# A change to a kernel

A Trainium2 kernel in Tile. Each change is traced through the code before it is run; then its result is given, and at the end why.

## The inputs

From the reference program:

~~~python
D_MODEL = 1024
BATCH = 1
SEQ = 1024
DEPTH = 2
D_MIX = D_MODEL
N_MIXERS = 4
D_GROUP = D_MIX // N_MIXERS
MLA_HEADS = 4
MLA_Q_RANK = D_MODEL // 4
MLA_KV_RANK = D_MODEL // 8
MLA_NOPE = 64
MLA_ROPE = 32
MLA_V = D_GROUP // MLA_HEADS
ROPE_THETA = 10000.0
CONV_WIDTH = 3
CONV_CH = D_GROUP
POOL_WINDOWS = (2, 4, 8, 16)
POOL_GROUPS = len(POOL_WINDOWS)
POOL_CH = D_GROUP // POOL_GROUPS
SWA_HEADS = 4
SWA_KV_HEADS = 2
SWA_HEAD_DIM = D_GROUP // SWA_HEADS
SWA_WINDOW = 128
BLOCK = 128
D_FF = -(-8 * D_MODEL // (3 * 256)) * 256
RMS_EPS = 1e-6
IN_SPLITS = (MLA_Q_RANK, MLA_KV_RANK, MLA_ROPE,
             CONV_CH, CONV_CH, CONV_CH,
             D_GROUP,
             SWA_HEADS * SWA_HEAD_DIM,
             SWA_KV_HEADS * SWA_HEAD_DIM,
             SWA_KV_HEADS * SWA_HEAD_DIM)
D_IN = sum(IN_SPLITS)
kernel_name = "hybrid_parallel_mla_conv_pool_swa"
_drawn_inputs = setup_inputs
def setup_inputs(seed: int = 0) -> dict:
    key = jax.random.key(seed)
    ks = jax.random.split(key, 17)
    f32 = jnp.float32
    def dense(k, shape, fan_in):
        return jax.random.normal(k, shape, f32) * fan_in ** -0.5
    def gain(k, shape):
        return 1.0 + 0.05 * jax.random.normal(k, shape, f32)
    return {
        "x": jax.random.normal(ks[0], (BATCH, SEQ, D_MODEL), f32),
        "attn_norm": gain(ks[1], (DEPTH, D_MODEL)),
        "w_in": dense(ks[2], (DEPTH, D_MODEL, D_IN), D_MODEL),
        "mla_q_norm": gain(ks[3], (DEPTH, MLA_Q_RANK)),
        "w_uq": dense(ks[4], (DEPTH, MLA_Q_RANK, MLA_HEADS * (MLA_NOPE + MLA_ROPE)), MLA_Q_RANK),
        "mla_kv_norm": gain(ks[5], (DEPTH, MLA_KV_RANK)),
        "w_ukv": dense(ks[6], (DEPTH, MLA_KV_RANK, MLA_HEADS * (MLA_NOPE + MLA_V)), MLA_KV_RANK),
        "conv_w": dense(ks[7], (DEPTH, CONV_WIDTH, CONV_CH), CONV_WIDTH),
        "pool_w": dense(ks[8], (DEPTH, POOL_GROUPS, POOL_CH, POOL_CH), POOL_CH),
        "pool_scale": gain(ks[9], (DEPTH, D_GROUP)),
        "swa_sinks": 0.5 * jax.random.normal(ks[10], (DEPTH, SWA_HEADS), f32),
        "mix_norm": gain(ks[11], (DEPTH, D_MIX)),
        "w_o": dense(ks[12], (DEPTH, D_MIX, D_MODEL), D_MIX),
        "ffn_norm": gain(ks[13], (DEPTH, D_MODEL)),
        "w_gate_up": dense(ks[14], (DEPTH, D_MODEL, 2 * D_FF), D_MODEL),
        "w_down": dense(ks[15], (DEPTH, D_FF, D_MODEL), D_FF),
        "final_norm": gain(ks[16], (D_MODEL,)),
    }
def setup_inputs(seed=0):
    import zlib
    import numpy as np
    out = dict(_drawn_inputs(seed))
    spreads = {}
    factors = {'mla_q_norm': 2.682}
    for name, (base, spread) in spreads.items():
        noise = np.random.default_rng([zlib.crc32(name.encode()), seed]).standard_normal(out[name].shape)
        drawn = base * np.exp(spread * noise) if base else spread * noise
        out[name] = __import__('jax').numpy.asarray(drawn.astype(out[name].dtype))
    for name, factor in factors.items():
        out[name] = (out[name] * factor).astype(out[name].dtype)
    return out
~~~

## The kernel

This version passes the check below. Parts that the changes do not touch are left out, as marked.

~~~python
import math
from collections import deque
from contextlib import ExitStack
import numpy as np
import concourse.bass as bass
import concourse.tile as tile
from concourse import mybir
from concourse._compat import with_exitstack
F32 = mybir.dt.float32
F32R = mybir.dt.float32r
AF = mybir.ActivationFunctionType
ALU = mybir.AluOpType
AX = mybir.AxisListType
P = 128
D = 1024
S = 1024
L = 2
HT = 512
NK = D // P
DFF = 2816
NFF = DFF // P
HEADS = 4
EPS = 1e-6
NEG = -1e30
POOL_W = (2, 4, 8, 16)
B11, B21, B22, N1, N2, T3, T4, B12 = range(8)
HALVES = (1, 0)
OUT_PARTS = tuple((d, t) for d in range(NK) for t in HALVES)
N_U = 47
NSP = 3
NG = NFF // 2
NPL = 3
PC_ATTN, PC_FFN, PC_MIX, PC_QN, PC_KVN, PC_CONV, PC_PS, PC_SINK = 0, 8, 16, 24, 26, 27, 33, 35
PC_N = 39
CC_ID, CC_E, CC_TRI, CC_SWA, CC_FIX, CC_INVW = 0, 128, 256, 768, 1792, 1824
CC_N = 1826
class Slots:
    def __init__(self, pool, n):
        self.pool = pool
        self.places = deque(range(n))
        self.halves = {F32: deque(), F32R: deque()}
        self.cur = [None] * n
        self.dt = [None] * n
    def pair(self, dt):
        i = self.places.popleft()
        self.cur[i] = self.pool.tile([P, 2, HT], dt, name=f"u{i}", tag=f"u{i}", bufs=1)
        self.dt[i] = dt
        return 2 * i
    def half(self, dt):
        h = self.halves[dt]
        if h:
            return h.popleft()
        i = self.pair(dt)
        h.append(i + 1)
        return i
    def free(self, i):
        h = self.halves[self.dt[i // 2]]
        if i ^ 1 in h:
            h.remove(i ^ 1)
            self.places.append(i // 2)
        else:
            h.append(i)
    def free_pair(self, i):
        self.places.append(i // 2)
class View:
    def __init__(self, slots, dt):
        self.s, self.dt = slots, dt
        self.free, self.free_pair = slots.free, slots.free_pair
    def half(self):
        return self.s.half(self.dt)
    def pair(self):
        return self.s.pair(self.dt)
    def ap(self, i):
        assert self.s.dt[i // 2] == self.dt
        return self.s.cur[i // 2][:, i % 2, :]
    def ap2(self, i):
        assert self.s.dt[i // 2] == self.dt and i % 2 == 0
        return self.s.cur[i // 2].rearrange("p a b -> p (a b)")
@with_exitstack
def trunk_kernel(ctx: ExitStack, tc: tile.TileContext, ins, out):
    nc = tc.nc
    act, dve, pe, pool, sp = nc.scalar, nc.vector, nc.tensor, nc.gpsimd, nc.sync
    cpool = ctx.enter_context(tc.tile_pool(name="const", bufs=1))
    wpool = ctx.enter_context(tc.tile_pool(name="w", bufs=2))
    tpool = ctx.enter_context(tc.tile_pool(name="tmp", bufs=6))
    spool = ctx.enter_context(tc.tile_pool(name="small", bufs=16))
    psum = ctx.enter_context(tc.tile_pool(name="ps", bufs=1, space=bass.MemoryType.PSUM))
    dpool = ctx.enter_context(tc.tile_pool(name="dram", bufs=1, space=bass.MemoryType.DRAM))
    slots = Slots(ctx.enter_context(tc.tile_pool(name="slots", bufs=1)), N_U)
    R, F = View(slots, F32R), View(slots, F32)
    def rd(ap):
        return ap.bitcast(F32)
    par = cpool.tile([P, L * PC_N + NK], F32, name="par")
    pool.dma_start(par, ins["params"])
    cst = cpool.tile([P, CC_N], F32, name="cst")
    ident = cst[:, CC_ID : CC_ID + P]
    ones = cpool.tile([P, P], F32, name="ones")
    dve.memset(ones, 1.0)
    ones_r = cpool.tile([P, P], F32R, name="ones_r")
    dve.tensor_copy(ones_r, ones)
    e_r = cpool.tile([P, P], F32R, name="e_r")
    nsink = cpool.tile([P, L * 4], F32, name="nsink")
    nffn = cpool.tile([P, L * NK], F32, name="nffn")
    act.preload_act_table_set("natural_log_exp_and_others")
    xs = dpool.tile([NK, P, S], F32, name="xs")
    xp = dpool.tile([NSP, P, S], F32, name="xp")
    xr = dpool.tile([NK, P, S], F32, name="xr")
    ad = [dpool.tile([P, NG * HT], F32, name=f"ad{n}") for n in range(7)]
    qd = dpool.tile([4, P, NK // 2 * NG * P], F32, name="qd")
    def dn_sums(l):
        n = HT // 2
        for c in range(0, NK // 2 * NG * P, n):
# ... lines 113 to 117 left out
            b11, b12, b21, b22 = (v[:, k] for k in range(4))
            for k, (o, u) in enumerate(((b22, b21), (b21, b11), (b11, b22), (b12, b11))):
                pool.tensor_tensor(out=o, in0=o, in1=u, op=ALU.add)
                if k % 2:
                    yield
            sp.dma_start(qd[:, :, cols].rearrange("b p n -> p b n"), v)
            F.free_pair(i)
    PS_BUFS = {"mm": 2, "s": 3, "t": 2, "pv": 1}
# ... lines 126 to 133 left out
    def ps(tag):
        if tag in turns:
            turns[tag].rotate(-1)
            tag = turns[tag][-1]
        return psum.tile([P, HT], F32, name=f"ps_{tag}", tag=tag, bufs=PS_BUFS[tag])
    def tmp(tag="te"):
        return tpool.tile([P, HT], F32, name=tag, tag=tag, bufs={"te": 2, "tn": 3, "tp": 3}[tag])
    def small(n):
        return spool.tile([P, n], F32, name=f"sm{n}", tag=f"sm{n}", bufs=16 if n < 16 else 2)
    ring = deque()
    def ring_next():
        if len(ring) == 2:
            ring_drop()
        ring.append((R.pair(), R.pair()))
        return ring[-1]
    def ring_drop():
        for i in ring.popleft():
            R.free_pair(i)
    def weights(src, n):
        if n > 2 * P:
            s = F.pair()
            raw = F.ap2(s)
            sp.dma_start(raw[:, :n], src)
            hi, lo = (R.ap2(i) for i in ring_next())
            F.free_pair(s)
        else:
            raw = wpool.tile([P, 2 * P], F32, name="vraw", tag="vraw")
            sp.dma_start(raw[:, :n], src)
            hi = wpool.tile([P, 2 * P], F32R, name="vhi", tag="vhi")
            lo = wpool.tile([P, 2 * P], F32R, name="vlo", tag="vlo")
        act.copy(hi[:, :n], raw[:, :n])
        dve.tensor_tensor(out=lo[:, :n], in0=raw[:, :n], in1=rd(hi[:, :n]), op=ALU.subtract)
        return hi, lo
    def rope_weights(l):
        s = F.half()
        raw = F.ap(s)
        sp.dma_start(raw, ins["w_kr"][l])
        w = R.ap2(ring_next()[0])
        F.free(s)
        rv = raw.rearrange("p (k c) -> p k c", k=NK)
        wv = w.rearrange("p (k h c) -> p k h c", k=NK, h=2)
        act.copy(wv[:, :, 0], rv)
        dve.tensor_tensor(out=wv[:, :, 1], in0=rv, in1=rd(wv[:, :, 0]), op=ALU.subtract)
        return w
    stream, fetched = deque(), deque()
    def expect(f, *args):
        stream.append((f, args))
    def expect_layer(l):
        for m in (2, 3, 0, 4, 5, 6, 1, 13, 14, 10, 11, 12, None, 7, 8, 9):
            if m is None:
                expect(rope_weights, l)
            else:
                expect(weights, ins["w_in"][l, m], 2 * HT)
        for d in range(NK):
            expect(weights, ins["w_o"][l, d, :, 2 * P :], 6 * P)
    def ahead():
        if stream and not fetched:
            f, args = stream.popleft()
            fetched.append(f(*args))
    def take():
        ahead()
        return fetched.popleft()
    def weights_slots(src, m, n):
        s = F.pair()
        raw = F.ap2(s)
        sp.dma_start(raw[:, : m * n].rearrange("p (m n) -> p m n", m=m), src)
        h, l = R.pair(), R.pair()
        F.free_pair(s)
        hi, lo = R.ap2(h)[:, : m * n], R.ap2(l)[:, : m * n]
        act.copy(hi, raw[:, : m * n])
        dve.tensor_tensor(out=lo, in0=raw[:, : m * n], in1=rd(hi), op=ALU.subtract)
        return h, l
    def mm3(o, terms, start=True, stop=True, again=False):
        n = len(terms)
        for k, (wh, wl, rh, rl) in enumerate(terms):
            for i, (w, r) in enumerate(((wh, rh), (wh, rl), (wl, rh))):
                pe.matmul(
                    o,
                    w,
                    r,
                    start=start and k == 0 and i == 0,
                    stop=stop and k == n - 1 and i == 2,
                    skip_group_check=again,
                )
    def split(hi, lo, f, gain=None):
        if gain is None:
            act.copy(hi, f)
            dve.tensor_tensor(out=lo, in0=f, in1=rd(hi), op=ALU.subtract)
        else:
            act.activation(hi, f, AF.Copy, scale=gain)
            dve.scalar_tensor_tensor(
                out=lo, in0=f, scalar=gain, in1=rd(hi), op0=ALU.mult, op1=ALU.subtract
            )
    def half_split(f, gain=None):
        h, l = R.half(), R.half()
        split(R.ap(h), R.ap(l), f, gain)
        return h, l
    whole = slice(0, HT)
    class SumSq:
        def __init__(self, n):
            self.n = n
            self.acc = [None, None]
            self.done = {}
            self.hl = {}
        def add(self, t, f, cols=whole):
            e = EPS * self.n / P
            m = self.done[t, cols.start] = self.done.get((t, cols.start), 0) + 1
            if self.acc[t] is None:
                self.acc[t] = F.half()
            a = F.ap(self.acc[t])[:, cols]
            if m == 1:
                act.activation(a, f, AF.Square)
                if self.n == P:
                    dve.tensor_scalar(out=a, in0=a, scalar1=e, scalar2=None, op0=ALU.add)
                return
            q = tmp("tn")[:, cols]
            act.activation(q, f, AF.Square)
            if m == self.n // P:
                dve.scalar_tensor_tensor(
                    out=a, in0=q, scalar=e, in1=a, op0=ALU.add, op1=ALU.add
                )
            else:
                dve.tensor_tensor(out=a, in0=a, in1=q, op=ALU.add)
        def parts(self, t, eng=pool):
            a, (h, lo) = F.ap(self.acc[t]), (R.half(), R.half())
            self.hl[t] = h, lo
            act.copy(R.ap(h), a)
            eng.tensor_tensor(out=R.ap(lo), in0=a, in1=rd(R.ap(h)), op=ALU.subtract)
        def rnorm(self, t, cols=whole, tag="t"):
            a, n = F.ap(self.acc[t])[:, cols], self.n
            p = ps(tag)[:, cols]
            if t in self.hl:
                for i, s in enumerate(self.hl[t]):
                    pe.matmul(p, ones_r, R.ap(s), start=i == 0, stop=i == 1)
                    R.free(s)
            else:
                pe.matmul(p, ones, a, start=True, stop=True)
            r0, q = tmp("tn")[:, cols], tmp("tn")[:, cols]
            act.activation(r0, p, AF.Ln, scale=1.0 / n)
            act.activation(r0, r0, AF.Exp, scale=-0.5)
            act.activation(q, r0, AF.Square)
            dve.scalar_tensor_tensor(
                out=q, in0=p, scalar=-0.5 / n, in1=q, op0=ALU.mult, op1=ALU.mult
            )
            dve.scalar_tensor_tensor(out=a, in0=q, scalar=1.5, in1=r0, op0=ALU.add, op1=ALU.mult)
            return self.acc[t]
    def mul_to(o, a, b):
        dve.tensor_tensor(out=o, in0=a, in1=b, op=ALU.mult)
    def pcol(l, c, rows=slice(0, P)):
        return par[rows, l * PC_N + c : l * PC_N + c + 1]
    hd = slice(0, 64)
    tl = slice(64, 128)
    x_in = ins["xT"]
    ss = SumSq(D)
    hh = [[None, None] for _ in range(NK)]
    xf = [[None, None] for _ in range(NK)]
    ratt = [None, None]
    def enter(t):
        for k in range(NK):
            s = xf[k][t] = F.half()
            sp.dma_start(F.ap(s), x_in[k, :, t * HT : (t + 1) * HT])
            hh[k][t] = half_split(F.ap(s), pcol(0, PC_ATTN + k))
    def enter_norm(t):
        for k in range(NK):
            ss.add(t, F.ap(xf[k][t]))
            F.free(xf[k][t])
        ratt[t] = ss.rnorm(t)
    def finish(x, t, cols):
        for d in range(NK):
            a = F.ap(x[d][t])[:, cols]
            g = par[:, L * PC_N + d : L * PC_N + d + 1]
            dve.scalar_tensor_tensor(
                out=a, in0=a, scalar=g, in1=F.ap(ratt[t])[:, cols], op0=ALU.mult, op1=ALU.mult
            )
            o = out[d, :, t * HT : (t + 1) * HT]
            sp.dma_start(o[:, cols], a)
    last_silu = None
    for l in range(L):
# ... lines 312 to 329 left out
        def project():
            w = take()
            pp = [proj(w, t) for t in range(2)]
            ahead()
            return pp
        def r_of(t):
            return F.ap(ratt[t])
        y = {}
        def ytiles(g):
            y[g] = [[F.half() for _ in range(2)] for _ in range(2)]
# ... lines 340 to 411 left out
        def swa_unit(g, i):
# ... lines 413 to 492 left out
            if i % 2:
                pyv = py.rearrange("p (i h q) -> p i h q", i=2, h=2)
                tt = tmp("tn")
                for h, rows in ((0, hd), (1, tl)):
                    tv = tt[rows, 0:256].rearrange("p (i q) -> p i q", i=2)
                    o = F.ap(y["d"][g][t])[rows, (b - 1) * P : (b + 1) * P]
                    act.copy(tv, pyv[tl, :, h, :])
                    dve.tensor_tensor(
                        out=o.rearrange("p (i q) -> p i q", i=2),
# ... lines 502 to 506 left out
        def swa_some(n):
            for _ in range(n):
                if units and qs[2 * units[0][0]][1] is not None:
                    g, i = units.popleft()
                    swa_unit(g, i)
                    if i == NK - 1:
                        for h in range(2):
                            for t in range(2):
                                R.free(qs[2 * g + h][t])
                        for n2 in range(2):
                            R.free_pair(kk[g][n2])
                            R.free(vs[g][n2])
        group_sq = {}
        def group_sums(g):
            sg = group_sq[g] = SumSq(2 * P)
            for t in range(2):
                for c in range(2):
                    sg.add(t, F.ap(y[g][c][t]))
                sg.parts(t)
        def group_scale(g):
            sg = group_sq[g]
            for t in range(2):
                r = sg.rnorm(t)
                for c in range(2):
                    a = F.ap(y[g][c][t])
                    mul_to(a, a, F.ap(r))
                F.free(r)
        mixed = {}
        def group_split(g, t):
            for c in range(2):
                s = y[g][c][t]
                order = "abcd".index(g)
                mixed[g, c, t] = half_split(F.ap(s), pcol(l, PC_MIX + 2 * order + c))
                F.free(s)
        y["b"] = [None, None]
        def conv(ct):
            z = F.pair()
            pp = project()
            for t in range(2):
                mul_to(F.ap(z + t), pp[t], r_of(t))
            yield
            pp = project()
            for t in range(2):
                f = tmp()
                mul_to(f, pp[t], r_of(t))
                mul_to(F.ap(z + t), F.ap(z + t), f)
            ac = F.pair()
            zf, af = F.ap2(z), F.ap2(ac)
            c = PC_CONV + ct
            act.activation(af, zf, AF.Copy, scale=pcol(l, c + 4))
            for lag, tap in ((1, c + 2), (2, c)):
                dve.scalar_tensor_tensor(
                    out=af[:, lag:],
                    in0=zf[:, : S - lag],
                    scalar=pcol(l, tap),
                    in1=af[:, lag:],
                    op0=ALU.mult,
                    op1=ALU.add,
                )
            F.free_pair(z)
            yield
            pp = project()
            for t in range(2):
                f = tmp()
                mul_to(f, pp[t], r_of(t))
                mul_to(F.ap(ac + t), F.ap(ac + t), f)
            y["b"][ct] = [ac, ac + 1]
            yield
# ... lines 575 to 579 left out
        raw = wpool.tile([P, 2 * P], F32, name="vraw", tag="vraw")
# ... lines 581 to 584 left out
        for ct in range(2):
# ... lines 586 to 591 left out
            def lagged(o, i, lag, rows=slice(0, P)):
                dve.tensor_copy(o[rows, :lag], i[rows, :lag])
                dve.tensor_tensor(
                    out=o[rows, lag:], in0=i[rows, lag:], in1=i[rows, : S - lag], op=ALU.add
                )
# ... lines 597 to 617 left out
            mul_to(sm, src[:, :16], cst[:, cf : cf + 16])
            dve.tensor_tensor(out=dst[:, :16], in0=sm, in1=uf[:, :16], op=ALU.subtract)
            F.free_pair(u)
            F.free_pair(b)
            for t in range(2):
                h, lo = half_split(dst[:, t * HT : (t + 1) * HT])
                p = ps("t")
                cs = slice(ct * P, (ct + 1) * P)
                mm3(p, [(wp[0][:, cs], wp[1][:, cs], R.ap(h), R.ap(lo))])
                act.activation(F.ap(y["c"][ct][t]), p, AF.Copy, scale=pcol(l, PC_PS + ct))
                R.free(h)
                R.free(lo)
            F.free_pair(a)
            swa_some(2)
        R.free(sw)
        rope = []
        for name in ("rope_k", "rope_q"):
            for t in range(2):
                rope.append(F.half())
                sp.dma_start(F.ap(rope[-1]), ins[name][:, t * HT : (t + 1) * HT])
        cq = [[None, None], [None, None]]
        sq_q = SumSq(2 * P)
        for m in range(2):
            pp = project() if m else nextp
            for t in range(2):
                f = tmp()
                mul_to(f, pp[t], r_of(t))
                cq[m][t] = half_split(f, pcol(l, PC_QN + m))
                sq_q.add(t, f)
            swa_some(2)
        for t in range(2):
            sq_q.parts(t)
        group_sums("c")
        ckv = [None, None]
        sq_kv = SumSq(P)
        pp = project()
        group_scale("c")
        for t in range(2):
            s = F.half()
            mul_to(F.ap(s), pp[t], r_of(t))
            sq_kv.add(t, F.ap(s))
            r = sq_kv.rnorm(t)
            mul_to(F.ap(s), F.ap(s), F.ap(r))
            F.free(r)
            ckv[t] = half_split(F.ap(s), pcol(l, PC_KVN))
            F.free(s)
        for t in HALVES:
            group_split("c", t)
        wkr = take()
        kb_ = [[[None, None], [None, None]] for _ in range(2)]
        for t in range(2):
            p = ps("mm")
            for k in range(NK):
                for n in range(2):
                    pe.matmul(
                        p,
                        wkr[:, k * P : (k + 1) * P],
                        R.ap(hh[k][t][n]),
                        start=k == 0 and n == 0,
                        stop=k == NK - 1 and n == 1,
                    )
            if t == 1:
                ahead()
            tk = rope[t]
            mul_to(F.ap(tk), F.ap(tk), r_of(t))
            f = tmp()
            mul_to(f, p, F.ap(tk))
            F.free(tk)
            kr = half_split(f)
            p = ps("t")
            for n in range(2):
                pe.matmul(p, e_r, R.ap(kr[n]), start=n == 0, stop=n == 1)
                R.free(kr[n])
            for s in range(2):
                kb_[s][0][t], kb_[s][1][t] = R.half(), R.half()
                split(R.ap(kb_[s][0][t])[tl], R.ap(kb_[s][1][t])[tl], p[tl])
        tq = []
        for t in range(2):
            s = rope[2 + t]
            r = sq_q.rnorm(t)
            mul_to(F.ap(s), F.ap(s), F.ap(r))
            F.free(r)
            tq.append(s)
        va = [None] * 4
        def values():
            wv = weights(ins["w_ukv"][l, :, 2 * P :], 2 * P)
            for jj in range(4):
                va[jj] = [R.half(), R.half()]
                t = jj // 2
                p = ps("mm")
                for b in range(2):
                    j = (jj % 2) * 2 + b
                    js = slice(j * P, (j + 1) * P)
                    mm3(
                        p[:, b * 256 : (b + 1) * 256],
                        [
                            (
                                R.ap(ckv[t][0])[:, js],
                                R.ap(ckv[t][1])[:, js],
                                wv[0][:, : 2 * P],
                                wv[1][:, : 2 * P],
                            )
                        ],
                    )
                pv = p.rearrange("p (b h d) -> p b h d", b=2, h=4)
                for hp in range(2):
                    o = R.ap(va[jj][hp]).rearrange("p (b h c d) -> p b h c d", b=2, h=2, c=2)
                    act.copy(o[:, :, :, 0, :], pv[:, :, 2 * hp : 2 * hp + 2, :])
                    dve.tensor_tensor(
                        out=o[:, :, :, 1, :],
                        in0=pv[:, :, 2 * hp : 2 * hp + 2, :],
                        in1=rd(o[:, :, :, 0, :]),
                        op=ALU.subtract,
                    )
        def v_of(j, h):
            o = R.ap(va[j // 2][h // 2])
            c = (j % 2) * 256 + (h % 2) * P
            return o[:, c : c + P]
        y["a"] = [[None, None], [None, None]]
        def keys(hp):
            w = weights(ins["w_ukv"][l, :, hp * P : (hp + 1) * P], P)
            for t in range(2):
                p = ps("s")
                mm3(p, [(w[0][:, :P], w[1][:, :P], R.ap(ckv[t][0]), R.ap(ckv[t][1]))])
                for s, own in ((0, hd), (1, tl)):
                    split(R.ap(kb_[s][0][t])[hd], R.ap(kb_[s][1][t])[hd], p[own])
        def queries(h, t):
            w = weights(ins["w_uq"][l, :, h * 2 * P : (h + 1) * 2 * P], 2 * P)
            p = ps("s" if h == 0 else "mm")
            mm3(
                p,
                [
                    (
                        w[0][:, m * P : (m + 1) * P],
                        w[1][:, m * P : (m + 1) * P],
                        R.ap(cq[m][t][0]),
                        R.ap(cq[m][t][1]),
                    )
                    for m in range(2)
                ],
            )
            f = tmp()
            mul_to(f, p, F.ap(tq[t]))
            return half_split(f)
# ... lines 762 to 829 left out
        def mix_values(h, t, pr, own):
            py = ps("pv")
            nj = 4 * t + 4
            for j in range(nj):
                b0 = max(j - 4 * t, 0)
                c0 = b0 * P
                p = ps("t")
                for b in range(b0, 4):
                    pe.transpose(
                        p[:, b * P : (b + 1) * P],
                        pr[b][j // 4][:, (j % 4) * P : (j % 4 + 1) * P],
                        ident,
                    )
                th, tlo = R.half(), R.half()
                split(R.ap(th)[:, c0:], R.ap(tlo)[:, c0:], p[:, c0:])
                if b0 == 3:
                    for s in (th, tlo):
                        pool.memset(rd(R.ap(s)[:, 256:384]), 0.0)
                    c0 = 256
                for n, s in enumerate((th, tlo)):
                    pe.matmul(
                        py[:, c0:],
                        v_of(j, h),
                        R.ap(s)[:, c0:],
                        start=j == 0 and n == 0,
                        stop=j == nj - 1 and n == 1,
                    )
                R.free(th)
                R.free(tlo)
            for s in own:
                F.free(s)
            if y["a"][h // 2][t] is None:
                y["a"][h // 2][t] = F.half()
            rows = hd if h % 2 == 0 else tl
            tt = tmp("tn")
            act.copy(tt[rows], py[tl])
            dve.tensor_tensor(
                out=F.ap(y["a"][h // 2][t])[rows], in0=py[hd], in1=tt[rows], op=ALU.add
            )
        x = [[None, None] for _ in range(NK)]
        def out_part(d, t):
# ... lines 871 to 882 left out
            mm3(p, terms)
            if t == HALVES[1]:
                ahead()
            dve.tensor_tensor(out=F.ap(s), in0=F.ap(s), in1=p, op=ALU.add)
            if d < NSP:
                sp.dma_start(xp[d][:, t * HT : (t + 1) * HT], F.ap(s))
                F.free(s)
            else:
                x[d][t] = s
        parts = deque(OUT_PARTS)
        coming = deque(OUT_PARTS)
        residual, out_w = [], []
        def fetch_x():
            if coming:
                d, t = coming.popleft()
                s = F.half()
                src = x_in[d] if l == 0 else xs[d]
                sp.dma_start(F.ap(s), src[:, t * HT : (t + 1) * HT])
                residual.append(s)
        def out_some(n):
            for _ in range(n):
                d, t = parts.popleft()
                out_part(d, t)
                if d == NK - 1:
                    for g in "dcb":
                        for c in range(2):
                            for s in mixed.pop((g, c, t)):
                                R.free(s)
        sg = SumSq(2 * P)
        def sums_a(t):
            for c in range(2):
                sg.add(t, F.ap(y["a"][c][t]))
            sg.parts(t)
        def norm_a(t):
            r = sg.rnorm(t)
            ma = []
            for c in range(2):
                a = F.ap(y["a"][c][t])
                mul_to(a, a, F.ap(r))
                ma.append(half_split(a, pcol(l, PC_MIX + c)))
                F.free(y["a"][c][t])
            F.free(r)
            return ma
        hb = [[None] * (NK // 2) for _ in range(8)]
        ss2 = SumSq(D)
        def minus(o, a, b):
            dve.scalar_tensor_tensor(
                out=o, in0=a, scalar=-1.0, in1=b, op0=ALU.mult, op1=ALU.subtract
            )
        def combine(j):
            (a0, b0), (a1, b1) = [[F.ap(x[2 * j + n][t]) for t in HALVES] for n in range(2)]
            c = PC_FFN + 2 * j
            g0, g1, n = pcol(l, c), pcol(l, c + 1), l * NK + 2 * j + 1
            v0, v1 = tmp("te"), tmp("te")
            act.activation(v0, b0, AF.Copy, scale=g0)
            act.activation(v1, b1, AF.Copy, scale=g1)
            n1, n2, t3, t4 = tmp("tp"), tmp("tp"), tmp("tp"), tmp("tp")
            dve.scalar_tensor_tensor(
                out=n1, in0=a0, scalar=g0, in1=v0, op0=ALU.mult, op1=ALU.subtract
            )
            minus(n2, n1, v1)
            hb[N2][j] = half_split(n2)
            hb[N1][j] = half_split(n1)
            dve.tensor_tensor(out=t3, in0=v1, in1=v0, op=ALU.subtract)
            hb[T3][j] = half_split(t3)
            dve.scalar_tensor_tensor(
                out=t4,
                in0=a1,
                scalar=nffn[:, n : n + 1],
                in1=n2,
                op0=ALU.mult,
                op1=ALU.subtract,
            )
            hb[T4][j] = half_split(t4)
            for n in range(2):
                for u in range(2):
                    F.free(x[2 * j + n][u])
        def out_last(t, ma):
            for d in range(NSP):
                x[d][t] = F.half()
                sp.dma_start(F.ap(x[d][t]), xp[d][:, t * HT : (t + 1) * HT])
            for d in range(NK):
                p = ps("wide")
                wh, wl = (R.ap2(i) for i in wa[d // 4])
                terms = []
                for c in range(2):
                    o = (d % 4) * 2 * P + c * P
                    ks = slice(o, o + P)
                    terms.append((wh[:, ks], wl[:, ks], R.ap(ma[c][0]), R.ap(ma[c][1])))
                mm3(p, terms)
                a = F.ap(x[d][t])
                dve.tensor_tensor(out=a, in0=a, in1=p, op=ALU.add)
                c = ((B11, B21), (B12, B22))[HALVES.index(t)][d % 2]
                hb[c][d // 2] = half_split(a, pcol(l, PC_FFN + d))
                sp.dma_start(xr[d][:, t * HT : (t + 1) * HT], a)
                ss2.add(t, a)
            for hl in ma:
                for s in hl:
                    R.free(s)
        def gu_load(f):
            raw = F.pair(), F.pair()
            for n in range(2):
                sp.dma_start(F.ap2(raw[n]), ins["w_gu"][l, f, n])
            return raw
        def pair_split(s):
            h, lo = R.pair(), R.pair()
            split(R.ap2(h), R.ap2(lo), F.ap2(s))
            return h, lo
        class GateUp:
            def __init__(self, f):
                self.raw = F.pair(), F.pair()
                for n in range(2):
                    sp.dma_start(F.ap2(self.raw[n]), ins["w_gu"][l, f, n])
            def sums(self):
                w1, w2 = self.raw
                q = self.q = F.pair()
                a11, a22, a21 = F.ap(w1), F.ap(w1 + 1), F.ap(w2 + 1)
                pool.tensor_tensor(out=F.ap(q + 1), in0=a21, in1=a22, op=ALU.add)
                pool.tensor_tensor(out=F.ap(q), in0=a21, in1=a11, op=ALU.add)
                pool.tensor_tensor(out=a21, in0=F.ap(q + 1), in1=a11, op=ALU.add)
            def split_plain(self):
                self.s1, self.s2 = pair_split(self.raw[0]), pair_split(self.raw[1])
                for i in self.raw:
                    F.free_pair(i)
            def split1(self):
                self.s1 = pair_split(self.raw[0])
            def split2(self):
                F.free_pair(self.raw[0])
                self.s2 = pair_split(self.raw[1])
            def split3(self):
                self.sq = pair_split(self.q)
                F.free_pair(self.q)
            def sum4(self):
                q4 = F.ap(self.raw[1])
                pool.tensor_tensor(out=q4, in0=q4, in1=F.ap(self.raw[1] + 1), op=ALU.add)
            def split4(self):
                self.s4 = half_split(F.ap(self.raw[1]))
                F.free_pair(self.raw[1])
        def product(p, w, b, start=True, stop=True, again=False):
            terms = []
            for j, hl in enumerate(b):
                ks = slice(j * P, (j + 1) * P)
                terms.append((w[0][:, ks], w[1][:, ks], R.ap(hl[0]), R.ap(hl[1])))
            mm3(p, terms, start, stop, again)
        def onto(p, w, b):
            product(p, w, b, False, True, True)
        def blocks(hl, n):
            return tuple(R.ap(i + n) for i in hl)
        def snap(p):
            o = tmp("tn")
            act.copy(o, p)
            return o
        def gu_start(w, between=None):
            w.pa, pd = ps("aa"), ps("ad")
            product(w.pa, blocks(w.s1, 0), hb[B11])
            k1 = snap(w.pa)
            if between:
                between()
            product(pd, blocks(w.s2, 0), hb[B21])
            w.gate = tmp("tp")
            dve.tensor_tensor(out=w.gate, in0=pd, in1=k1, op=ALU.add)
        steps = ((0, 0), (0, 1), (1, 0), (1, 1), (2, 0), (2, 1), (3, 1), (3, 0))
        pieces = (0, 3, 2, 2, 1, 1, 2, 2)
        conv1 = conv(1)
        group_sums("d")
        next(conv1)
        group_scale("d")
        keys(0)
        group_split("d", 1)
        prev = None
        qn = queries(*steps[0])
        for n, (h, t) in enumerate(steps):
            if n == 4:
                keys(1)
# ... lines 1057 to 1062 left out
            if n == 0:
                group_split("d", 0)
                next(conv1)
                for k in range(NK):
                    for u in range(2):
                        for s in hh[k][u]:
                            R.free(s)
                for u in range(2):
                    F.free(ratt[u])
                group_sums("b")
                qn = queries(*steps[1])
                values()
                group_scale("b")
                group_split("b", 1)
                group_split("b", 0)
                fetch_x()
                fetch_x()
            if prev:
                mix_values(*prev)
            prev = (h, t, *pr)
            out_some(pieces[n])
            if n == 6:
                for sl in cq + [ckv]:
                    for u in range(2):
                        for s in sl[u]:
# ... lines 1088 to 1093 left out
                for jj in range(4):
                    R.free(va[jj][0])
                wa = []
                for k in range(2):
                    src = ins["w_o"][l, 4 * k : 4 * k + 4, :, : 2 * P]
                    wa.append(weights_slots(src.rearrange("d p n -> p d n"), 4, 2 * P))
        for n in range(2):
            R.free(kb_[1][n][1])
            R.free(va[2 + n][1])
        sums_a(1)
        mix_values(*prev)
        ma1 = norm_a(1)
        for n in range(2):
            R.free(kb_[1][n][0])
            R.free(va[n][1])
        sums_a(0)
        out_some(len(parts))
        ma0 = norm_a(0)
        out_last(HALVES[0], ma1)
        while ring:
            ring_drop()
        std = [GateUp(f) for f in range(2)]
        std[0].split_plain()
        out_last(HALVES[1], ma0)
        for pair in wa:
            for i in pair:
                R.free_pair(i)
        std[1].split_plain()
        acts = {f: [] for f in range(NPL)}
        def plain(f, u):
            w, b = std[f], ((B11, B21), (B12, B22))[u]
            pg, pu = ps("wide"), ps("wide")
            product(pg, blocks(w.s1, 0), hb[b[0]], True, False)
            product(pg, blocks(w.s2, 0), hb[b[1]], False, True)
            product(pu, blocks(w.s2, 1), hb[b[0]], True, False)
            product(pu, blocks(w.s1, 1), hb[b[1]], False, True)
            waiting.append((f, u, pg, pu))
            if u:
                for i in w.s1 + w.s2:
                    R.free_pair(i)
        pending = None
        r2, waiting, raw_gates, gates = [], [], [], []
        def plain_gates():
            for f, u, pg, pu in waiting:
                gate = tmp("tp")
                mul_to(gate, pg, r2[u])
                raw_gates.append((f, u, gate, pu))
            waiting.clear()
        def plain_silus():
            for f, u, gate, pu in raw_gates:
                silu(gate, r2[u])
                gates.append((f, u, gate, pu))
            raw_gates.clear()
        def plain_acts():
            for f, u, gate, pu in gates:
                acts[f].append(F.half())
                mul_to(F.ap(acts[f][u]), pu, gate)
            gates.clear()
        def neg_mul(o, a, b):
            dve.scalar_tensor_tensor(
                out=o, in0=a, scalar=-1.0, in1=b, op0=ALU.mult, op1=ALU.mult
            )
        def silu(g, r):
            nonlocal last_silu
            last_silu = act.activation(g, g, AF.Silu)
            pool.tensor_tensor(out=g, in0=g, in1=r, op=ALU.mult)
# ... lines 1160 to 1173 left out
        def second(f, gate, up):
            silu(gate, r2[1])
            acts[f].append(F.half())
            neg_mul(F.ap(acts[f][1]), up, gate)
        def used(*cs):
            for c in cs:
                for hl in hb[c]:
                    for i in hl:
                        R.free(i)
        def ad_of(c, g):
            return ad[c][:, g * HT : (g + 1) * HT]
        NM = NK // 2
        KW = NG * P
        order = (B11, B21, N1, N2, T3, T4, B22)
        class Wide:
            def __init__(self, v):
                self.v, self.i = v, (v.pair(), v.half())
            def parts(self):
                return self.v.ap2(self.i[0]), self.v.ap(self.i[1])[:, : KW - 2 * HT]
            def col(self, j):
                p, h = self.parts()
                return p[:, j * P : (j + 1) * P] if j < NK else h[:, (j - NK) * P :][:, :P]
            def free(self):
                self.v.free_pair(self.i[0])
                self.v.free(self.i[1])
        def dn_raw(c, m):
            w = Wide(F)
            q = {N1: 3, N2: 0, T3: 2, B22: 1}
            src = qd[q[c]] if c in q else ins["w_dn"][l, {B11: 0, B21: 1, T4: 3}[c]]
            for o, a, b in zip(w.parts(), (0, 2 * HT), (2 * HT, KW)):
                sp.dma_start(o, src[:, m * KW + a : m * KW + b])
            return w
        def dn_weights(raw):
            h, lo = Wide(R), Wide(R)
            for o, q, f in zip(h.parts(), lo.parts(), raw.parts()):
                split(o, q, f)
            raw.free()
            return h, lo
        def dn_acts(c, n):
            return dn_acts_split(*dn_acts_raw(c, n))
        def dn_acts_raw(c, n):
            if 2 * n + 1 < NG:
                s = F.pair()
                sp.dma_start(F.ap2(s), ad[c][:, 2 * n * HT : (2 * n + 2) * HT])
                return s, True
            s = F.half()
            sp.dma_start(F.ap(s), ad_of(c, 2 * n))
            return s, False
        def dn_acts_split(s, both):
            if both:
                h, lo = R.pair(), R.pair()
                split(R.ap2(h), R.ap2(lo), F.ap2(s))
                F.free_pair(s)
                return [(h, lo), (h + 1, lo + 1)]
            hl = half_split(F.ap(s))
            F.free(s)
            return [hl]
        NA = (NG + 1) // 2
        units = [(c, m) for c in order for m in range(NM)]
# ... lines 1233 to 1235 left out
        def dn_start(n):
            if n < 2:
                raws.append(dn_raw(*units[n]))
            first.append([dn_acts_raw(order[0], 2 * n + i) for i in range(2)])
            if n == 1:
                wq.append(dn_weights(raws.popleft()))
            if n > 0:
                for r in first.popleft():
                    cur.extend(dn_acts_split(*r))
        def norm(u):
            r2.append(F.ap(ss2.rnorm(HALVES[u], tag="pv")))
        std.append(GateUp(2))
        plain(0, 0)
        combine(0)
        ss2.parts(HALVES[0])
        plain(1, 0)
        norm(0)
        combine(1)
        plain_gates()
        ss2.parts(HALVES[1])
        plain(0, 1)
        norm(1)
        plain_silus()
        plain_gates()
        combine(2)
        plain_acts()
        std[2].split_plain()
        w = GateUp(3)
        plain(1, 1)
# ... lines 1265 to 1278 left out
        plain_gates()
        for hl in hb[B12]:
            for i in hl:
                R.free(i)
        w.split3()
# ... lines 1284 to 1363 left out
        if pl is not None:
            tc.add_manual_dep(
# ... lines 1366 to 1371 left out
        ss = SumSq(D)
# ... lines 1373 to 1375 left out
        def done(d, t):
            a = F.ap(x[d][t])
            if not last:
                hh[d][t] = half_split(a, pcol(l + 1, PC_ATTN + d))
                sp.dma_start(xs[d][:, t * HT : (t + 1) * HT], a)
            for cols in [whole] if not last or t == 0 else [slice(0, 256), slice(256, HT)]:
                ss.add(t, a[:, cols], cols)
            if not last:
                F.free(x[d][t])
        def evac(c, m, p, cols=whole):
            d, t, op = {
                B11: (2 * m, 0, ALU.add),
                B21: (2 * m, 0, ALU.add),
                N1: (2 * m + 1, 1, ALU.subtract),
                N2: (2 * m, 1, ALU.add),
                T3: (2 * m + 1, 1, ALU.subtract),
                T4: (2 * m + 1, 0, ALU.subtract),
                B22: (2 * m, 1, ALU.add),
            }[c]
            a = F.ap(x[d][t])[:, cols]
            dve.tensor_tensor(out=a, in0=a, in1=p[:, cols], op=op)
        def accumulate(p, w, c, j, cols=whole):
            first = c in (B11, B21, N1)
            hl = [R.ap(i)[:, cols] for i in cur[j]]
            mm3(p[:, cols], [(w[0].col(j), w[1].col(j), *hl)], j == 0 and first, j == NG - 1, not first)
# ... lines 1401 to 1406 left out
        for n, (c, m) in enumerate(units):
# ... lines 1408 to 1424 left out
            elif c in (B21, N1):
                banks["c", m] = ps("dc")
            p = banks["c" if c in (B21, N1, B22) else "a", m]
            if last and c == B22:
                tail.append((m, p, w))
# ... lines 1430 to 1445 left out
            elif c == T4:
                done(2 * m + 1, 0)
                done(2 * m + 1, 1)
            elif c == B22:
                done(2 * m, 1)
                if m == 0:
                    expect_layer(l + 1)
                    ahead()
                if m == 1:
                    ss.parts(0)
                if m == 2:
                    ratt[0] = ss.rnorm(0, tag="pv")
                if m == NM - 1:
                    ratt[1] = ss.rnorm(1, tag="pv")
        for cols in (slice(0, 256), slice(256, HT)) if last else ():
            for m, p, w in tail:
                for j in range(NG):
                    accumulate(p, w, B22, j, cols)
                if cols.start == 0 and m == 0:
                    ratt[0] = ss.rnorm(0, tag="pv")
                    finish(x, 0, whole)
                evac(B22, m, p, cols)
                ss.add(1, F.ap(x[2 * m][1])[:, cols], cols)
            ratt[1] = ss.rnorm(1, cols, tag="s")
            finish(x, 1, cols)
def _constants():
# ... lines 1472 to 1474 left out
    cos, sin = np.cos(ang).astype(f).T, np.sin(ang).astype(f).T
    cc, ss = np.concatenate([cos, cos]), np.concatenate([-sin, sin])
    sc = f(1.0 / math.sqrt(96.0))
    rope_q = np.concatenate([np.full((64, S), sc, f), cc * sc, ss * sc]).astype(f)
    rope_k = np.concatenate([cc, ss, cc, ss]).astype(f)
    c = np.zeros((P, CC_N), f)
    p = np.arange(P)
# ... lines 1482 to 1499 left out
    def tiles(w):
        l, k, n = w.shape
        return w.reshape(l, k // P, P, n // P, P).transpose(0, 3, 2, 1, 4)
    def cols(v):
        return v.reshape(L, -1, P).transpose(2, 0, 1)
# ... lines 1505 to 1509 left out
    cq, ckv, kr, gb, gc, u, pl, q, k, v = (w[:, :, o[n] : o[n + 1]] for n in range(10))
# ... lines 1511 to 1564 left out
def kernel(**inputs):
    import concourse.bacc as _bacc
    import concourse.tile as _tile
    from concourse import mybir as _mybir
    from concourse.bass_utils import run_bass_kernel_spmd as _run
    arrays = _layout({k: np.asarray(v) for k, v in inputs.items()})
    nc = _bacc.Bacc("TRN2", target_bir_lowering=False, num_devices=1, dynamic_dma_scratch_size=2048)
    feeds, ins = {}, {}
    for name, a in arrays.items():
        feeds[f"in_{name}"] = a
        ins[name] = nc.dram_tensor(
            f"in_{name}", a.shape, _mybir.dt.from_np(a.dtype), kind="ExternalInput"
        ).ap()
    o = nc.dram_tensor("out_0", (NK, P, S), F32, kind="ExternalOutput").ap()
    with _tile.TileContext(nc) as tc:
        trunk_kernel(tc, ins, o)
    r = _run(nc, [feeds], core_ids=[0])
    got = np.asarray(r.results[0]["out_0"]).reshape(D, S)
    return np.ascontiguousarray(got.T).reshape(1, S, D)
~~~

## The check

Each version is built for the chip and then run in the instruction-level simulator with its race detector on. The run must end, and the outputs must be finite and agree with the reference within bounds. A version can fail by a data race, a semaphore race, a deadlock, NaN or inf, wrong values, a read of memory that it has not written, or a refusal by the build. The simulator fills memory that was never written with NaN and refuses most reads of bytes that still belong to an earlier tile. Tile gives a tile its slot at its first write; tiles of one tag take their slots in the order in which the code first writes them, while other ready work may be reordered; a deadlock over slots is found when the kernel is built.

## Change 1, to the kernel above

~~~diff
--- before.py
+++ after.py
@@ -162,7 +162,7 @@
             hi = wpool.tile([P, 2 * P], F32R, name="vhi", tag="vhi")
             lo = wpool.tile([P, 2 * P], F32R, name="vlo", tag="vlo")
         act.copy(hi[:, :n], raw[:, :n])
-        dve.tensor_tensor(out=lo[:, :n], in0=raw[:, :n], in1=rd(hi[:, :n]), op=ALU.subtract)
+        (pool if n > 2 * P else dve).tensor_tensor(out=lo[:, :n], in0=raw[:, :n], in1=rd(hi[:, :n]), op=ALU.subtract)
         return hi, lo
     def rope_weights(l):
         s = F.half()
@@ -520,8 +520,12 @@
         def group_sums(g):
             sg = group_sq[g] = SumSq(2 * P)
             for t in range(2):
-                for c in range(2):
-                    sg.add(t, F.ap(y[g][c][t]))
+                s = sg.acc[t] = F.half()
+                q, (a, b) = F.half(), (F.ap(y[g][c][t]) for c in range(2))
+                pool.tensor_tensor(out=F.ap(s), in0=a, in1=a, op=ALU.mult)
+                pool.tensor_tensor(out=F.ap(q), in0=b, in1=b, op=ALU.mult)
+                pool.tensor_tensor(out=F.ap(s), in0=F.ap(s), in1=F.ap(q), op=ALU.add)
+                F.free(q)
                 sg.parts(t)
         def group_scale(g):
             sg = group_sq[g]
@@ -529,7 +533,7 @@
                 r = sg.rnorm(t)
                 for c in range(2):
                     a = F.ap(y[g][c][t])
-                    mul_to(a, a, F.ap(r))
+                    pool.tensor_tensor(out=a, in0=a, in1=F.ap(r), op=ALU.mult)
                 F.free(r)
         mixed = {}
         def group_split(g, t):
@@ -651,18 +655,19 @@
         ckv = [None, None]
         sq_kv = SumSq(P)
         pp = project()
-        group_scale("c")
         for t in range(2):
             s = F.half()
             mul_to(F.ap(s), pp[t], r_of(t))
             sq_kv.add(t, F.ap(s))
+            sq_kv.parts(t)
+            ckv[t] = s
+        def latent(t):
+            s = ckv[t]
             r = sq_kv.rnorm(t)
             mul_to(F.ap(s), F.ap(s), F.ap(r))
             F.free(r)
             ckv[t] = half_split(F.ap(s), pcol(l, PC_KVN))
             F.free(s)
-        for t in HALVES:
-            group_split("c", t)
         wkr = take()
         kb_ = [[[None, None], [None, None]] for _ in range(2)]
         for t in range(2):
@@ -678,6 +683,9 @@
                     )
             if t == 1:
                 ahead()
+            if t == 0:
+                group_scale("c")
+            latent(t)
             tk = rope[t]
             mul_to(F.ap(tk), F.ap(tk), r_of(t))
             f = tmp()
@@ -691,6 +699,8 @@
             for s in range(2):
                 kb_[s][0][t], kb_[s][1][t] = R.half(), R.half()
                 split(R.ap(kb_[s][0][t])[tl], R.ap(kb_[s][1][t])[tl], p[tl])
+        for t in HALVES:
+            group_split("c", t)
         tq = []
         for t in range(2):
             s = rope[2 + t]
~~~

### Trace

1. The hunks in order.
 a. `weights`: for `n > 2 * P` the `lo` subtraction moves from the Vector queue to GpSimd. It touches `raw` (an F pair) and `hi`, `lo` (R pairs of `ring`).
 b. `group_sums`: the two `sg.add` calls become three GpSimd `tensor_tensor` ops over `F.ap(s)`, `F.ap(q)` and the two y halves. `sg.acc[t]` is set by hand, and `q` is one more F half.
 c. `group_scale`: the multiply by `r` goes to GpSimd.
 d. The latent block: `rnorm`, the multiply and the split move into `latent(t)`. `sq_kv.parts(t)` is added, and `ckv[t]` holds an F half until `latent`. `group_scale("c")` and `group_split("c", t)` are removed from their old places.
 e. Rope-key loop: `group_scale("c")` is called at t == 0, and `latent(t)` on each trip.
 f. `group_split("c", t)` returns after the loop.

2. Hunk a. The operands are `raw[:, :n]` F32, `rd(hi[:, :n])` F32 and `lo` F32R, all in SBUF. GpSimd has no PSUM port, as the Trainium skill's PSUM page says, and none is used here. `parts` already runs `eng=pool` with an F32R output and an `rd(...)` input, the same form. Does `F.free_pair(s)`, called before the reads, release the raw bytes early? It only returns a place number; the next tile of that tag waits for every accessor of the old one, the GpSimd read included. That closes it.

3. Hunk b, lifetimes and names. `q, (a, b) = F.half(), (F.ap(...) for c in range(2))` unpacks two generator values, so `a` and `b` are the halves for c = 0 and 1. `s` and `q` are both written before the add reads them. `F.free(q)` follows the add, and `sg.parts(t)` then reads `F.ap(self.acc[t])`, which is `s`. In-place `out=F.ap(s), in0=F.ap(s)` covers the same range element by element. Every cross-engine edge is drawn by Tile's dependency tracking. Memory order is sound.

4. Hunk b, values. The old path for n = 256 has `e = EPS * self.n / P`, i.e. 1e-6 * 256 / 128 = 2e-6 per partition. On the second call `m == self.n // P` (2 == 2), so `scalar=e ... op0=ALU.add` adds it. The ones matmul over 128 partitions then gives sum + 2.56e-4, and `scale=1.0 / n` makes that mean + 1e-6. The new path has no `e`, and neither `parts` nor `rnorm` adds one. So `rnorm` now computes `Ln(sum / 256)` with no floor. Question: can the sum be exactly zero in some column?

5. Groups "d" and "b" for that question. "d" is attention output. "b" at token 0 is z * tap * a gate from dense random weights, not zero across 256 channels. Tiny means are improbable, and a missing 1e-6 would be small there. Neither is a concern by itself.

6. Group "c" at token 0. The printed writes are `lagged`: `dve.tensor_copy(o[rows, :lag], i[rows, :lag])`, then for columns from `lag` on, the sum with the shifted column. For windows 2, 4, 8, 16 column 0 is only ever copied, so the running sum at column 0 equals `uf[:, 0]`. Then `mul_to(sm, src[:, :16], cst[:, cf : cf + 16])` and `out=dst[:, :16], in0=sm, in1=uf[:, :16], op=ALU.subtract`.
 The factor at column 0 sits in `_constants`, whose fill lines are left out. The printed lines do narrow it: a special table of 16 columns beside `CC_INVW` is needed only when the first tokens divide by a shorter count. With a constant 1/window the copied prefix would already be right and no table would be required. At token 0 the count is 1, so the factor is 1.0 and `dst[:, 0] = u - u = 0` exactly in all channels.

7. Following that zero. `half_split(dst[...])` gives hi = 0 and lo = 0 in column 0 of t = 0. `mm3` gives p[:, 0] = 0 for both ct, and the `AF.Copy` with `pool_scale` keeps 0. Thus `y["c"][0][0]` and `y["c"][1][0]` have column 0 all zero over 256 channels.
 In `group_sums("c")`, 0*0 + 0*0 = 0 on every partition, hi = lo = 0, and the ones matmul gives 0. In `rnorm`, `act.activation(r0, p, AF.Ln, scale=1.0 / n)` sees 0, giving -inf. `Exp` with scale -0.5 sees +inf and gives +inf. `Square` gives +inf. `(p * -0.5/n) * q` is 0 * inf = NaN, so `a` becomes NaN, and `group_scale` writes 0 * NaN = NaN into y["c"]. The per-function zero result of Ln is not listed in the Trainium skill, but the mathematical value is not finite. Before the change the argument was 1e-6 and r was 1000, with 0 * 1000 = 0.
 From there `group_split("c", 0)` carries it into `mixed`, and the `w_o` product spreads it to all of token 0.

8. Hunk c: SBUF operands, `F.free(r)` after the readers. Legal and ordered.

9. Hunks d and e. `sq_kv.add` with n == P takes the `m == 1` branch and does add `e`, so the latent norm keeps its floor. `parts` fills `hl`, and `rnorm` reads and frees those halves. `pp[t]` from `project` is read before `take()` of `wkr`. `latent(t)` comes while `p` of tag "mm" is pending; it uses `ps("t")` and two "tn" tiles, and needs nothing that depends on that `p`. `ckv[t]` becomes a pair of R halves before `keys` and `values` read it. For t = 0, `group_scale("c")` takes two "t" turns, each consumed in its own `rnorm`. No cycle appears.

10. Hunk f: `group_split("c", t)` runs after `group_scale("c")` and long before `out_some` first reads `mixed`. Slot use rises by a few halves: `q` briefly, the kv parts, and "c" staying F rather than split. The total of 47 places depends on left-out lines, so it is not formed here. An empty `places` deque would end the build, but nothing printed points to that.

11. Weighing. Engine moves, order and lifetimes close on the printed lines. The dropped epsilon in `group_sums` bites on every schedule: token 0 of the pooled group is exactly zero, so `Ln(0)` and then 0 * inf give NaN in both layers. The remaining uncertainty is the unseen table value at column 0 and the unseen slot total. The forecast is a NaN or inf on the way to the output.

Verdict before the run: it produces NaN or inf (chance of passing: 6 in 100).

### Result

The version produced NaN or inf.

~~~text
NonfiniteError: dt.float32@ps_t_1706_set:[[512, 128], [1, 512]]_acted has 128 nonfinite elements, 0.1953125%
~~~

## Trying a fix

Step 7 found this fault. `ps_t_1706` is the `ps("t")` tile that `rnorm` passes to `Ln`; 128 of its 128 × 512 elements, 0.1953125%, make one full column, matching token 0 of "c". `group_sums` must restore `EPS * self.n / P`, here `EPS * 2`.

~~~diff
--- before.py
+++ after.py
@@ -526,4 +526,7 @@
                 pool.tensor_tensor(out=F.ap(q), in0=b, in1=b, op=ALU.mult)
                 pool.tensor_tensor(out=F.ap(s), in0=F.ap(s), in1=F.ap(q), op=ALU.add)
+                pool.tensor_scalar(
+                    out=F.ap(s), in0=F.ap(s), scalar1=EPS * 2, scalar2=None, op0=ALU.add
+                )
                 F.free(q)
                 sg.parts(t)
~~~

Each partition gains 2e-6, so the ones matmul gives at least 2.56e-4 and `Ln` sees at least 1e-6, as before the change. The new op works in place on an SBUF half, so no slot or PSUM tile is added. The build already placed all slots. The risks are the GpSimd form of `tensor_scalar`, which no printed line uses, and a later fault that the early stop hid; both look small. Chance of passing: 87 in 100.

The patched version passed the check.

The run confirms that adding `EPS * 2` cures the fault and that GpSimd's `tensor_scalar` builds and runs here; the patched version was not run on a chip. All six hunks of change 1 stay, with one more Pool op for each call of `group_sums` and each t. That the bad column is token 0 of "c" still rests on left-out lines, which the run did not test. The printed code shows no other place to mend: `sq_kv.add` keeps its epsilon.

## Why change 1 failed

The rule is the code's own arithmetic: the argument of `Ln` in `rnorm` has a floor only if whoever fills `acc` adds `e`, since `parts` and `rnorm` add none. Before the change, the second call of `sg.add` did so for each group. A chip would be harmed too if its Ln(0) is infinite, because `in0=p` times an infinite square is a NaN (not run).

The trace in hindsight. Steps 4 and 7 decided it: the missing 2e-6 per partition, then Ln(0). Step 10 is false in "Slot use rises by a few halves: ... and "c" staying F rather than split": `half_split` turns one F half into two R halves, so leaving "c" unsplit holds 4 halves instead of 8 and lowers use for that span. Step 6 inferred the factor 1.0 from a table whose filling is left out, and the pooling lines are partly left out; one bad column agrees with it. The NaN steps after Ln in step 7, and "in both layers" in step 11, were not reached by the failing run. The slot total of step 10 is settled only so far that both versions were built and run. The patched version passed, so no second fault showed.

To carry over. When a helper that accumulates squares is replaced by inline ops, check that the epsilon it folded in on a particular call is still added. Then look for a column that is exactly zero before a logarithm.
